# A change to a kernel

A Trainium2 kernel in raw Bass for eight cores. Each change is traced through the code before it is run; then its result is given, and at the end why.

## The inputs

From the reference program:

~~~python
D_MODEL = 1024
BATCH = 4
SEQ = 8192
DEPTH = 1
N_MEM = 256
HEAD_DIM = 64
N_ATTN_HEADS = 8
N_MEM_HEADS = 4
POOL_WINDOWS = (2, 4, 8, 16)
N_POOL_GROUPS = 4
POOL_GROUP_DIM = 64
D_ATTN = N_ATTN_HEADS * HEAD_DIM
D_POOL = N_POOL_GROUPS * POOL_GROUP_DIM
D_XMEM = N_MEM_HEADS * HEAD_DIM
D_MIX = D_ATTN + D_POOL + D_XMEM
D_IN = 3 * D_ATTN + D_POOL + D_XMEM
DILATED = ((128, 1), (512, 4), (2048, 16))
BLK = 128
D_FF = 4 * D_MODEL
EPS = 1e-6
kernel_name = 'hymba_dilated_pool_memory_layer'
def setup_inputs(seed: int = 0) -> dict:
    key = jax.random.key(seed)
    ks = jax.random.split(key, 13)
    def nrm(k, shape, fan_in):
        return jax.random.normal(k, shape, jnp.float32) * (fan_in ** -0.5)
    def gain(k, shape):
        return 1.0 + 0.1 * jax.random.normal(k, shape, jnp.float32)
    return {
        'x': jax.random.normal(ks[0], (BATCH, SEQ, D_MODEL), jnp.float32),
        'mem': jax.random.normal(ks[1], (BATCH, N_MEM, D_MODEL), jnp.float32),
        'g_mix': gain(ks[2], (DEPTH, D_MODEL)),
        'w_in': nrm(ks[3], (DEPTH, D_MODEL, D_IN), D_MODEL),
        'g_mem': gain(ks[4], (DEPTH, D_MODEL)),
        'w_mem_kv': nrm(ks[5], (DEPTH, D_MODEL, 2 * D_XMEM), D_MODEL),
        'w_pool': nrm(ks[6], (DEPTH, N_POOL_GROUPS, POOL_GROUP_DIM, POOL_GROUP_DIM), POOL_GROUP_DIM),
        'pool_scale': gain(ks[7], (DEPTH, D_POOL)),
        'w_out': nrm(ks[8], (DEPTH, D_MIX, D_MODEL), D_MIX),
        'g_ffn': gain(ks[9], (DEPTH, D_MODEL)),
        'w_ff1': nrm(ks[10], (DEPTH, D_MODEL, D_FF), D_MODEL),
        'w_ff2': nrm(ks[11], (DEPTH, D_FF, D_MODEL), D_FF),
        'g_final': gain(ks[12], (D_MODEL,)),
    }
~~~

## The kernel

This version passes the check below. Parts that the changes do not touch are left out, as marked.

~~~python
import math
import numpy as np
from contextlib import ExitStack
import concourse.bass as bass
import concourse.mybir as mybir
from concourse.bass_utils import run_bass_kernel_spmd
F32 = mybir.dt.float32
BF16 = mybir.dt.bfloat16
AF = mybir.ActivationFunctionType
ALU = mybir.AluOpType
D = 1024
SEQ = 8192
NB = 4
TOK = 512
NHALO = 4
NOWN = 8
NT = NHALO + NOWN
LAST = NT - 1
EPS = 1e-6
NRING = 3
KSLOTS = 2
NPB = 4
NBATCH = 24
P_V, P_K, P_Q, P_UM = 0, 1, 2, 3
P_WOUT = 4
P_FF1 = 6
P_FF2 = 14
P_KVM = 22
NPIECES = 23
G_MIX, G_FFN, G_FIN, G_MEM = 0, 1, 2, 3
SLOT = {P_V: 0, P_UM: 1, P_K: 2}
PROJ = {"v": P_V, "k": P_K, "q": P_Q, "u": P_UM}
KORD = (6, 7, 4, 5, 0, 1, 2, 3)
PARTS = ((0, 256), (256, 384), (384, 512))
NRAW = 8
class Signal:
    def __init__(self, sem, known):
        self.sem, self.known = sem, known
        self.value, self.after, self.passed = 0, {}, {}
    def up(self, event, by=1):
        self.value += by
        self.after[event] = self.value
        return self.sem, by
    def wait_ge(self, engine, event):
        value = self.known[event] if self.known else 1
        if self.passed.get(str(engine.engine), 0) < value:
            self.passed[str(engine.engine)] = value
            engine.wait_ge(self.sem, value)
    def wait_last(self, engine):
        engine.wait_ge(self.sem, max(self.known.values()) if self.known else 1)
def xbuf(j):
    return (1, 0, 2, 1, 0, 1)[j] if j <= NHALO + 1 else (j + 1) % 2
def merged(groups, side):
    side = sorted(side, key=lambda t: t[0])
    out, p = [], 0
    for s, g in enumerate(groups):
        while p < len(side) and side[p][0] <= s:
            out += side[p][1]
            p += 1
        out += g
    for _, g in side[p:]:
        out += g
    return out
# ... lines 64 to 83 left out
PIECES = ring_pieces()
POOL_STEPS = {True: 14, False: 10}
def pos_square(kind, j, at, pitch):
    return [(at + pitch * k, [("sq", kind, j, k)]) for k in range(8)]
def pos_norm(kind, j, at, pitch):
    return [(at + pitch * k, [("norm", kind, j, k)]) for k in range(8)]
def ends_pair(i):
    return i in (1, 3) or (i >= 4 and (i - 4) % 5 == 4)
def out_chunk(i):
    return 6 + i // 2 if i < 4 else (i - 4) // 5
def pos_attention(j, pitch, at=0):
    out = []
    for i in range(0, NBATCH, 2):
        p0 = at + pitch * i
        out.append((p0, [("front", j, i), ("front", j, i + 1)]))
        out.append((p0 + 2, [("back", j, i, "pool")]))
        out.append((p0 + (4 if ends_pair(i) else 3), [("back", j, i + 1, "pool")]))
        out += [(p0 + 4, [("shiftk", j, out_chunk(b))]) for b in (i, i + 1) if ends_pair(b) and i >= 4 and j < LAST]
    return out
def issues(order):
    out, n = [], 3
    for step in order:
# ... lines 106 to 116 left out
def halo_order():
    o = []
    for k in range(8):
        o.append(("chunk", 0, k))
        if k % 2 == 1:
            o.append(("stir", k, (5, 5, 3, 0)[k // 2]))
    o.append(("xload", "sp", 3, "h"))
    for q in range(4):
        o += [("castw", P_K, q, "act"), ("ksweep", 0, q)]
    o += [("castw", P_V, 0, "act"), ("castw", P_V, 1, "dve"), ("castw", P_V, 2, "act"), ("stat", "mix", 0),
          ("castw", P_V, 3, "dve"), ("column", 0)]
    o += [("kout", 0, ol) for ol in range(4)] + [("vsweep", 0, q) for q in range(4)] + [("vrest", 0)]
    o += [("chunk", 1, k) for k in range(8)] + [("xload", "sp", 4, "h")]
    o += [("vout", 0, b) for b in (3, 0, 1, 2)] + [("hput", 0)] + [("ksweep", 1, q) for q in range(4)]
    o += [("stat", "mix", 1), ("column", 1)] + [("kout", 1, ol) for ol in range(4)]
    o += [("chunk", 2, k) for k in range(8)] + [("vsweep", 1, q) for q in range(4)] + [("vrest", 1)]
    o += [("chunk", 3, k) for k in range(2)] + [("vout", 1, b) for b in (3, 0, 1, 2)] + [("hput", 1)]
    o += [("ksweep", 2, q) for q in range(3)] + [("stat", "mix", 2), ("column", 2), ("loadum",), ("ksweep", 2, 3)]
    o += [("chunk", 3, k) for k in range(2, 8)] + [("kout", 2, ol) for ol in range(4)]
    o += [("vsweep", 2, q) for q in range(4)] + [("stat", "mix", 3)] + [("norm", "mix", 3, k) for k in range(8)]
    o += [("vrest", 2), ("loadmem",)]
    o += [("vout", 2, b) for b in (3, 0, 1, 2)] + [("hput", 2)] + [("ksweep", 3, q) for q in range(4)]
    o += [("sq", "mix", 4, k) for k in range(4)] + [("kout", 3, 0), ("kout", 3, 1)]
    o += [("sq", "mix", 4, k) for k in range(4, 8)] + [("kout", 3, 2), ("kout", 3, 3)]
    o += [("vsweep", 3, q) for q in range(4)] + [("stat", "mix", 4), ("margin",)]
    o += [("norm", "mix", 4, k) for k in range(8)] + [("vrest", 3), ("xload", "sp", 5, "h")]
    o += [("vout", 3, b) for b in range(4)] + [("vread", 3), ("hget",)]
    return o
def first_projections():
    j = NHALO
    groups = [[("usweep", q)] for q in range(4)] + [[("proj", j, "v", b, 2)] for b in range(4)]
    groups[-1] = groups[-1] + [("vread", j)]
    groups += [[("proj", j, n, ol, 2)] for n in "kq" for ol in range(4)] + [[("mem", n)] for n in range(4)]
    side = [(8, [("writeback",)])]
    side += pos_square("mem", 0, 0, 0.3) + [(5, [("stat", "mem", 0)])] + pos_norm("mem", 0, 5.2, 0.3)
    side += pos_square("mix", j + 1, 7, 0.5) + [(15, [("stat", "mix", j + 1)])] + pos_norm("mix", j + 1, 15.3, 0.5)
    side += [(5.5 + 0.6 * n, [("pool", j, n)]) for n in range(POOL_STEPS[True] + 1)] + [(16.5, [("maps", j)])]
    return merged(groups, side) + [("xload", "pool", j, "r"), ("xload", "pool", j + 2, "h")]
def first_attention():
# ... lines 156 to 158 left out
    for name, ol in (("k", 0), ("k", 1), ("q", 0), ("k", 2), ("q", 1), ("k", 3)):
        left += [(0, ("proj", j, name, ol, 0)), (9 + 5 * ol, ("proj", j, name, ol, 1))]
    o, used, fronts, kept = [], 0, 0, None
    def fill(n):
        while n and left and fronts >= left[0][0]:
            step = left.pop(0)[1]
            if step[2] == "k" and step[4] == 1:
                o.append(("shiftk", NHALO, step[3]))
            o.append(step)
            n -= 1
# ... lines 169 to 194 left out
    first, last = j == NHALO, j == LAST
# ... lines 196 to 219 left out
    def release():
        now = list(held)
        held.clear()
        held.extend(("rawsq",) + g[1:] for g in now if g[0] == "scale")
        return now
# ... lines 225 to 239 left out
    first, last = j == NHALO, j == LAST
# ... lines 241 to 272 left out
def full_order():
    o = halo_order() + first_projections() + first_attention()
    for j in range(NHALO, NT):
        o += mix_order(j) + ffn_order(j)
    return issues(o)
def mm_banks(order):
    out, n = {}, 0
    for step in order:
# ... lines 281 to 284 left out
        elif name in ("mem", "wout", "ff1", "ff2part"):
# ... lines 286 to 297 left out
def score_banks(order):
    out, n = {}, 0
    for step in order:
        if step[0] in ("front", "maps") or step[:2] == ("stat", "ffn") and step[2] > NHALO:
            out[step] = n % 2
            n += 1
    return out
def square_buffers(order):
    out, n = {}, 0
    two = ["sq0", "sq1"]
    four = two + ["P0", "P1"]
    six = four + ["P2", "P3"]
    for step in order:
# ... lines 311 to 322 left out
def piece_end(step):
    name = step[0]
    if name == "wout" and step[2] % 4 == 3 or name == "ff1" and step[2] % 4 == 3:
        return step
    if name == "ff2" and step[3] % 2 == 1 and step[4] == 1:
        return step[:4]
    if name == "proj" and step[4] and step[3] == 3:
        return step[:4]
    return None
def emit(nc, known):
    order = full_order()
    MM, SC, SQB = mm_banks(order), score_banks(order), square_buffers(order)
    PIECE = {}
    for n, (pi, j, _, _) in enumerate(PIECES[3:], 3):
        PIECE[pi, j] = n
    def din(name, shape, dtype=F32):
        return nc.dram_tensor(name, shape, dtype, kind="ExternalInput").ap()
    xh = din("xh", [NHALO + NOWN, 128, 8, TOK])
    xr = din("xr", [NOWN, 128, 8, TOK])
# ... lines 342 to 344 left out
    cE1 = din("cE1", [128, 8, 2, 128], BF16)
    cE4 = din("cE4", [128, 8, 2, 128], BF16)
    cM16 = din("cM16", [96, 3, 8, 32], BF16)
    cwpool = din("cwpool", [128, 2, 128])
    csm = din("csm", [128, 8])
    cpc = din("cpc", [128, 2, 16])
    outd = nc.dram_tensor("out", [NOWN, 128, 8, TOK], F32, kind="ExternalOutput").ap()
    sc = nc.dram_tensor("wscratch", [NPIECES, 128, 4096], BF16).ap()
    vs = nc.dram_tensor("vscratch", [3, TOK, 768], BF16).ap()
    vsh = nc.dram_tensor("hscratch", [NHALO - 1, TOK, 768], BF16).ap()
    signals = {}
    with ExitStack() as es:
        def sb(name, shape, dtype):
            return es.enter_context(nc.sbuf_tensor(name, shape, dtype))
        def psum(name, shape, dtype):
            return es.enter_context(nc.psum_tensor(name, shape, dtype))
        def signal(name):
            signals[name] = Signal(es.enter_context(nc.semaphore(name)), known.get(name))
            return signals[name]
        ring = [sb(f"ring{i}", [128, 4096], BF16) for i in range(NRING)]
        KT = sb("KT", [128, 4, KSLOTS * TOK], BF16)
        Vd1 = sb("Vd1", [128, 5, 4 * 192], BF16)
        Vd4 = sb("Vd4", [128, KSLOTS, 4, 4 * 192], BF16)
        K16 = sb("K16", [128, 4, 16, 3, 32], BF16)
        V16 = sb("V16", [128, 16, 4 * 192], BF16)
        Q = sb("Q", [128, 4, 16, 32], BF16)
        QM = sb("QM", [128, 2, TOK], BF16)
        U = sb("U", [128, 2, 16 + TOK], F32)
# ... lines 373 to 378 left out
        X = [sb(f"X{i}", [128, 8, TOK], F32) for i in range(2)]
# ... lines 380 to 405 left out
        half = [scb[i // 2][:, i % 2, :] for i in range(4)]
# ... lines 407 to 413 left out
        RAW = ["P0", "P1", "P2", "P3", "rt0", "rt1", "sq0", "sq1"]
        thirds = [sq[0][:].bitcast(BF16)[:, 0:TOK], sq[0][:].bitcast(BF16)[:, TOK:2 * TOK], sq[1][:].bitcast(BF16)[:, 0:TOK]]
        xq_in = [[signal(f"xq{i}_{h}") for h in range(4)] for i in range(2)]
        x_in = {(q, i, h): signal(f"x_{q}{i}_{h}") for q in ("sp", "pool") for i in range(3) for h in range(2)
                if q == "sp" or i < 2}
        staged_in = {P_K: [signal(f"stk{h}") for h in range(4)], P_V: [signal(f"stv{h}") for h in range(4)]}
        ring_in = [signal(f"ring_in{s}") for s in range(NRING)]
        ring_cast = [signal(f"ring_cast{s}") for s in range(NRING)]
        ring_back = [signal(f"ring_back{s}") for s in range(NRING)]
        q_in, q_back, kvm_in, mem_in = signal("q_in"), signal("q_back"), signal("kvm_in"), signal("mem_in")
        const_in, gc_in, csm_in, cpc_in = signal("const_in"), signal("gc_in"), signal("csm_in"), signal("cpc_in")
        col_in = [signal(f"col_in{i}") for i in range(2)]
        v_out = {q: [signal(f"v_out_{q}{b}") for b in range(4)] for q in ("sp", "pool")}
        v_in = {q: [signal(f"v_in_{q}{i}") for i in range(2)] for q in ("sp", "pool")}
        v16_in, hput_in = signal("v16_in"), [signal(f"hput{i}") for i in range(NHALO - 1)]
        stored = [[signal(f"stored{i}_{h}") for h in range(2)] for i in range(2)]
        last_io = [signal(f"last{k}") for k in range(8)]
        keyed, valued_h, summed_pe = signal("halo_keys"), signal("halo_values"), signal("norm_sums")
        margined, used_u = signal("halo_u"), signal("first_u")
        mm_done, scored, weighed, mapped = signal("mm_done"), signal("scored"), signal("weighed"), signal("mapped")
        gained_a, squared, rooted, copied_a = signal("gained_a"), signal("squared"), signal("rooted"), signal("copied_a")
        cast_a, exped, denom, relued = signal("cast_a"), signal("exped"), signal("denom"), signal("relued")
        raw_sq, split_a, y_pooled = signal("raw_sq"), signal("split_a"), signal("y_pooled")
        gained_v, summed, normed, copied_v = signal("gained_v"), signal("summed"), signal("normed"), signal("copied_v")
        cast_v, masked, numer, resid = signal("cast_v"), signal("masked"), signal("numer"), signal("resid")
        relu_sq, scaled, split_v, pooled = signal("relu_sq"), signal("scaled"), signal("split_v"), signal("pooled")
        set_v, v_copied, finished, y_last = signal("set_v"), signal("v_copied"), signal("finished"), signal("y_last")
        filled, y_mixed, shifted = signal("filled"), signal("y_mixed"), signal("shifted")
        pe, act, dve, pool, sp = nc.tensor, nc.scalar, nc.vector, nc.gpsimd, nc.sync
        queue = {"sp": sp, "pool": pool, "act": act}
        back_of = {P_V: (ring_back[0], P_V), P_UM: (ring_back[1], P_UM), P_K: (ring_back[2], P_K), P_Q: (q_back, P_Q)}
        back_of |= {pi: (ring_back[n % NRING], n) for n, (pi, _, _, back) in enumerate(PIECES) if back}
        def h_of(j):
            return h2T if j <= NHALO + 1 and j % 2 == 1 else hT
        def tokens(kind, j):
            return PARTS[j] if kind == "part" else (0, 256) if kind == "mem" else (0, TOK)
        def acc_of(kind, j):
            lo, hi = tokens(kind, j)
            if kind == "mem":
                return val[:, lo:hi]
            return (acc[j % 2] if kind == "mix" and j <= NHALO + 1 else acc[1] if kind in ("fin", "part") else acc[0])[:, lo:hi]
        def x_of(kind, j):
            lo, hi = tokens(kind, j)
            if kind == "mem":
                return memf
            return X[LAST % 2][:, :, lo:hi] if kind == "part" else X[xbuf(j)] if kind == "mix" else X[j % 2]
        def x_landed(engine, j, k):
            if j <= 1:
                xq_in[xbuf(j)][k // 2].wait_ge(engine, ("h", j))
            else:
                x_in["sp" if j <= NHALO + 1 else "pool", xbuf(j), k // 4].wait_ge(engine, ("h", j))
        def h_ready(j, k):
            if j < NHALO - 1:
                (gained_a if k % 2 == 0 else gained_v).wait_ge(pe, ("mix", j, k))
            else:
                normed.wait_ge(pe, ("mix", j, k))
        def landed(n):
            (ring_in if PIECES[n][2] else ring_cast)[n % NRING].wait_ge(pe, n)
        def slot_free(engine, n, ended):
            mm_done.wait_ge(engine, ended)
            old = PIECES[n - NRING][0]
            if n < 2 * NRING or PIECES[n - NRING][3]:
                back_of[old][0].wait_ge(engine, back_of[old][1])
        def has_terms(kind, j):
            return kind == "mix" and j > NHALO + 1 or kind == "ffn" and NHALO < j < LAST
# ... lines 479 to 508 left out
        def tensor_program():
            free = {}
            def take(*banks):
                for bank in banks:
                    for done, event in free.pop(bank, ()):
                        done.wait_ge(pe, event)
            def product(out, lhs, rhs, k, n):
                return pe.matmul(out, lhsT=lhs, rhs=rhs, start=k == 0, stop=k == n - 1)
            def halo_tokens(j, k, b):
                t = h_of(j)[:, k, :]
                return t.rearrange("p (a s) -> p a s", s=4)[:, :, b] if j < NHALO - 1 else t[:, b * 128:(b + 1) * 128]
            def halo_values(j, ks, bs):
# ... lines 521 to 523 left out
                for k in ks:
                    (cast_v if k // 2 % 2 else cast_a).wait_ge(pe, (P_V, k // 2))
                    h_ready(j, k)
                    for b in bs:
# ... lines 528 to 533 left out
            def a_ready(j, f):
                if j in (NHALO, LAST) and f < NRAW:
                    raw_sq.wait_ge(pe, (j, f))
                else:
                    relu_sq.wait_ge(pe, (j, f))
            for step in order:
# ... lines 540 to 545 left out
                elif name == "ksweep":
                    _, j, q = step
                    w = ring[SLOT[P_K]][:].rearrange("p (k c) -> p k c", k=8)
                    for k in (2 * q, 2 * q + 1):
                        cast_a.wait_ge(pe, (P_K, k // 2))
                        h_ready(j, k)
                        for ol in range(4):
# ... lines 553 to 651 left out
                elif name == "front":
# ... lines 653 to 655 left out
                    if i < 4:
                        copied_a.wait_ge(pe, ("mem", 3))
                        (copied_v if j == NHALO + 1 else copied_a).wait_ge(pe, ("u", j, 2 + i // 2))
                    else:
                        pr = (i - 4) // 5
                        (copied_v if j == NHALO + 1 else copied_a).wait_ge(pe, ("k", j, pr))
                        copied_a.wait_ge(pe, ("q", j, pr))
                        if i == 8 and j > NHALO:
                            shifted.wait_ge(pe, (j - 1, 3))
                    for c0, nc_, l, q in bt["qk"]:
                        for hh in range(2):
# ... lines 667 to 675 left out
                elif name == "back":
                    _, j, i, _ = step
                    bt, P = batch(j, i), Pbuf[i % NPB]
                    if i >= 4:
                        filled.wait_ge(pe, "last")
                        n = (i - 4) % 5
                        if n < 2 and j == NHALO + 1:
                            v_copied.wait_ge(pe, 3)
                        elif n < 2:
                            copied_a.wait_ge(pe, ("v", j, 3))
                            if j == NHALO:
                                set_v.wait_ge(pe, ("v", j, 3))
                        elif n == 2:
                            v_in["sp" if j <= NHALO + 1 else "pool"][j % 2].wait_ge(pe, j)
                            if j == NHALO:
                                v_in["sp"][(j - 1) % 2].wait_ge(pe, j - 1)
                        elif n == 4:
                            v16_in.wait_ge(pe, j - 2)
                        masked.wait_ge(pe, (j, i))
                    else:
                        set_v.wait_ge(pe, "vmA")
                        exped.wait_ge(pe, (j, i))
                    n = len(bt["pv"])
                    for hh in range(2):
                        if bt["first"]:
                            take(f"ob{hh}")
                        v0, by_residue = bt["v0"] + 64 * hh, ob[hh][:].rearrange("p (r i) -> p r i", r=16)
# ... lines 703 to 727 left out
                elif name == "wout":
# ... lines 729 to 733 left out
                    for m, k in enumerate(KORD):
# ... lines 735 to 738 left out
                        else:
                            y_mixed.wait_ge(pe, (j, k))
                        ins = product(mm[b][:], w[:, k, (d % 4) * 128:(d % 4) * 128 + 128], yT[:, k, :], m, 8)
                    ins.then_inc(*mm_done.up(step))
# ... lines 743 to 795 left out
        def scalar_program():
# ... lines 797 to 802 left out
            def square(kind, j, k):
                buf, (lo, hi) = SQB[kind, j, k], tokens(kind, j)
                for done, event in free.get(buf, ()):
                    done.wait_ge(act, event)
                act.activation(out=wide[buf][:, 0:hi - lo], in_=x_of(kind, j)[:, k, :], func=AF.Square).then_inc(
                    *squared.up((kind, j, k)))
                if (kind, j, k) != ("part", len(PARTS) - 1, 7):
                    free[buf] = [(summed, (kind, j, max(k, 1)))]
            for step in order:
# ... lines 812 to 835 left out
                elif name == "split" and step[3] % 2 == 0:
# ... lines 837 to 840 left out
                    else:
                        split_v.wait_ge(act, (kind, j, 1))
                    act.copy(out=thirds[n // 2], in_=acc_of(kind, j)).then_inc(*split_a.up((kind, j, n)))
                elif name == "stat":
                    _, kind, j = step
# ... lines 846 to 859 left out
                elif name == "column":
                    j = step[1]
                    rooted.wait_ge(act, ("mix", j))
                    if j == 2:
                        copied_a.wait_ge(act, ("v", 0, 2))
                    act.dma_start(out=colr[j % 2][:], in_=acc_of("mix", j)[0:1, :].rearrange("o (a s) -> o a s", s=4)
                                  ).then_inc(*col_in[j % 2].up(j, 16))
                elif name == "castw" and step[3] == "act":
                    _, pi, h, _ = step
                    staged_in[pi][h].wait_ge(act, pi)
                    act.copy(out=ring[SLOT[pi]][:, 1024 * h:1024 * h + 1024], in_=staged[pi][h]).then_inc(
                        *cast_a.up((pi, h)))
                elif name == "kout" and step[1] == NHALO - 1:
                    _, j, ol = step
                    keyed.wait_ge(act, (j, ol))
                    act.copy(out=KT[:, ol, j % KSLOTS * TOK:(j % KSLOTS + 1) * TOK], in_=half[ol]).then_inc(*copied_a.up(("k", j, ol)))
                elif name == "vout":
                    _, j, b = step
                    bank = (ob[0], ob[1], mm[1], mm[0])[b][:].rearrange("p (c s d) -> p c s d", c=4, s=2)
                    valued_h.wait_ge(act, (j, b))
                    if j < NHALO - 1:
                        col_in[j % 2].wait_ge(act, j)
                        if j == 2:
                            hput_in[0].wait_ge(act, 0)
                        act.activation(out=Vd4[:, j % 2, b, :].rearrange("p (c s d) -> p c s d", c=4, s=3)[:, :, 0::2, :],
                                       in_=bank, func=AF.Copy, scale=colr[j % 2][:, b:b + 1]).then_inc(
                            *copied_a.up(("v", j, b)))
                    else:
                        act.copy(out=Vd1[:, (4 * j + b) % 5, :].rearrange("p (c s d) -> p c s d", c=4, s=3)[:, :, 0::2, :],
                                 in_=bank).then_inc(*copied_a.up(("v", j, b)))
                elif name == "usweep" and step[1] == 3:
                    for ol in range(4):
                        used_u.wait_ge(act, ol)
# ... lines 893 to 895 left out
                        else:
                            ins = act.copy(out=QM[:, ol - 2, :].rearrange("p (r c) -> p r c", r=16),
                                           in_=half[ol].rearrange("p (c r) -> p r c", r=16))
                        ins.then_inc(*copied_a.up(("u", NHALO, ol)))
                elif name == "proj" and step[4]:
                    _, j, what, i, _ = step
                    bank = mm[MM[step[:4]]]
                    if what == "v" and j != NHALO + 1:
# ... lines 904 to 908 left out
                        act.copy(out=Vd1[:, (4 * j + i) % 5, :].rearrange("p (c s d) -> p c s d", c=4, s=3)[:, :, 0::2, :],
                                 in_=bank[:].rearrange("p (c s d) -> p c s d", c=4, s=2)).then_inc(*copied_a.up((what, j, i)))
                    elif what == "k" and j != NHALO + 1:
                        mm_done.wait_ge(act, step[:4])
                        s = j % KSLOTS
                        if j > NHALO:
                            shifted.wait_ge(act, (j - 1, i))
                        act.copy(out=KT[:, i, s * TOK:(s + 1) * TOK], in_=bank[:]).then_inc(*copied_a.up((what, j, i)))
                    elif what == "q":
                        mm_done.wait_ge(act, step[:4])
                        act.copy(out=Q[:, i, :, :], in_=bank[:].rearrange("p (c r) -> p r c", r=16)).then_inc(
                            *copied_a.up((what, j, i)))
                    elif what == "u" and i > 1 and j != NHALO + 1:
                        mm_done.wait_ge(act, step[:4])
                        act.copy(out=QM[:, i - 2, :].rearrange("p (r c) -> p r c", r=16),
                                 in_=bank[:].rearrange("p (c r) -> p r c", r=16)).then_inc(*copied_a.up((what, j, i)))
                elif name == "mem":
                    n = step[1]
                    bank = mm[MM[step]][:, 0:256]
                    mm_done.wait_ge(act, step)
                    if n < 2:
                        act.copy(out=kmT[:, n, :], in_=bank).then_inc(*copied_a.up(step))
                    else:
                        set_v.wait_ge(act, "vmA")
                        act.copy(out=vmA[:, n - 2, :].rearrange("p (c s d) -> p c s d", c=2, s=3)[:, :, 0::2, :],
                                 in_=bank.rearrange("p (c s d) -> p c s d", c=2, s=2)).then_inc(*copied_a.up(step))
                elif name == "front":
                    _, j, i = step
# ... lines 937 to 1001 left out
        def vector_program():
# ... lines 1003 to 1022 left out
            for step in order:
                name = step[0]
                if name == "chunk":
                    _, j, k = step
                    if j < NHALO - 1 and k % 2 == 1:
# ... lines 1028 to 1031 left out
                        dve.tensor_scalar(out=h_of(j)[:, k, :], in0=X[xbuf(j)][:, k, :], scalar1=gc[:, G_MIX, k:k + 1],
                                          scalar2=None, op0=ALU.mult).then_inc(*gained_v.up(("mix", j, k)))
                    add_square("mix", j, k)
                elif name == "sq":
# ... lines 1036 to 1042 left out
                elif name == "castw" and step[3] == "dve":
                    _, pi, h, _ = step
                    staged_in[pi][h].wait_ge(dve, pi)
                    dve.tensor_copy(out=ring[SLOT[pi]][:, 1024 * h:1024 * h + 1024], in_=staged[pi][h]).then_inc(
                        *cast_v.up((pi, h)))
                elif name == "kout" and step[1] < NHALO - 1:
                    _, j, ol = step
                    keyed.wait_ge(dve, (j, ol))
                    rooted.wait_ge(dve, ("mix", j))
                    dve.tensor_tensor(out=K16[:, ol, :, j, :], in0=acc_of("mix", j).rearrange("p (i r) -> p r i", r=16),
                                      in1=half[ol].rearrange("p (i r) -> p r i", r=16), op=ALU.mult).then_inc(
                        *copied_v.up(("k", j, ol)))
                elif name == "margin":
                    set_v.wait_ge(dve, "U")
                    margined.wait_ge(dve, 1)
                    for ol in range(2):
                        dve.tensor_copy(out=U[:, ol, 0:16], in_=half[1][:, 16 * ol:16 * ol + 16]).then_inc(
                            *copied_v.up(("margin", ol)))
                elif name == "norm":
                    _, kind, j, k = step
# ... lines 1063 to 1069 left out
                    dve.scalar_tensor_tensor(out=out, in0=x, scalar=gc[:, g, k:k + 1], in1=acc_of(kind, j), op0=ALU.mult,
                                             op1=ALU.mult).then_inc(*normed.up((kind, j, k)))
                elif name == "proj" and step[4]:
                    _, j, what, i, _ = step
                    bank = mm[MM[step[:4]]]
                    if what == "v" and j == NHALO:
                        copied_a.wait_ge(dve, (what, j, i))
                        dve.memset(Vd1[:, (4 * j + i) % 5, :].rearrange("p (c s d) -> p c s d", c=4, s=3)[:, :, 1, :],
                                   1.0).then_inc(*set_v.up((what, j, i)))
# ... lines 1079 to 1084 left out
                    elif what == "k" and j == NHALO + 1:
                        s = j % KSLOTS
                        mm_done.wait_ge(dve, step[:4])
                        shifted.wait_ge(dve, (j - 1, i))
                        dve.tensor_copy(out=KT[:, i, s * TOK:(s + 1) * TOK], in_=bank[:]).then_inc(*copied_v.up((what, j, i)))
                    elif what == "u" and i < 2:
# ... lines 1091 to 1101 left out
                elif name == "front" and step[2] >= 4:
# ... lines 1103 to 1105 left out
                    P = Pbuf[i % NPB][0:bt["keys"]].rearrange("p h (a q) -> p h a q", a=a)
                    const_in.wait_ge(dve, "all")
                    exped.wait_ge(dve, (j, i))
                    dve.tensor_tensor(out=P, in0=P, in1=m, op=ALU.mult).then_inc(*masked.up((j, i)))
                elif name == "back" and ends_pair(step[2]):
                    _, j, i, e = step
# ... lines 1112 to 1118 left out
                    if e == "dve":
                        denom.wait_ge(dve, (j, i))
                        numer.wait_ge(dve, (j, i, 1))
                        dve.tensor_tensor(out=yT[:, ch, :], in0=val[:], in1=den[:], op=ALU.mult).then_inc(*y_last.up((j, ch)))
                    y_before = (y_last if e == "dve" else y_mixed, (j, ch))
                elif name == "pool":
# ... lines 1125 to 1131 left out
                elif name == "gain" and step[2] % 2 == 1:
                    _, j, d = step
                    resid.wait_ge(dve, ("wout", j, d))
                    dve.tensor_scalar(out=hT[:, d, :], in0=X[j % 2][:, d, :], scalar1=gc[:, G_FFN, d:d + 1], scalar2=None,
                                      op0=ALU.mult).then_inc(*gained_v.up(("raw", j, d)))
                elif name == "scale":
                    _, j, f = step
                    r = wide[RAW[f]]
                    relued.wait_ge(dve, (j, f))
                    rooted.wait_ge(dve, ("ffn", j))
                    dve.tensor_tensor(out=r, in0=r, in1=acc_of("ffn", j), op=ALU.mult).then_inc(*scaled.up((j, f)))
                elif name == "asq":
                    _, j, f = step
# ... lines 1145 to 1147 left out
                    if j == NHALO and f < 16:
                        for b in range(4):
                            v_out["sp"][b].wait_ge(dve, NHALO + 1)
                    dve.tensor_tensor(out=aT[:, f % 16, :], in0=r, in1=r, op=ALU.mult).then_inc(*relu_sq.up((j, f)))
                elif name == "ff2" and step[4]:
                    _, j, h, d, _ = step
# ... lines 1154 to 1162 left out
                elif name == "finish":
# ... lines 1164 to 1168 left out
                    dve.tensor_tensor(out=x, in0=x, in1=acc_of("part", i).unsqueeze(1).to_broadcast([128, k1 - k0, hi - lo]),
                                      op=ALU.mult).then_inc(*finished.up((i, k0)))
        def pool_step(j, n):
            W = 16 + TOK
# ... lines 1173 to 1175 left out
            if n == 0:
                csm_in.wait_ge(dve, "scales")
                for ol in range(2):
                    (copied_a if j == NHALO else copied_v).wait_ge(dve, ("u", j, ol))
                if j == NHALO:
                    copied_v.wait_ge(dve, ("margin", 1))
# ... lines 1182 to 1214 left out
        def load_x(q, j, kind, h):
# ... lines 1216 to 1230 left out
            source = xh[j] if kind == "h" else xr[j - NHALO]
            queue[q].dma_start(out=X[i][:, 4 * h:4 * h + 4, :], in_=source[:, 4 * h:4 * h + 4, :]).then_inc(
                *x_in[q, i, h].up((kind, j), 16))
        def put_v(q, j, b):
            e = queue[q]
            if j >= NHALO + 2:
                v16_in.wait_ge(e, j - 3)
            if j in (NHALO, NHALO + 1):
                set_v.wait_ge(e, ("v", j, b))
            else:
                copied_a.wait_ge(e, ("v", j, b))
            source = vt[:, b, :] if j == NHALO + 1 else Vd1[:, (4 * j + b) % 5, :]
            e.dma_start(out=vs[j % 3][b * 128:(b + 1) * 128, :], in_=source).then_inc(*v_out[q][b].up(j, 16))
        def get_v(q, j):
            e = queue[q]
            for b in range(4):
                v_out[q][b].wait_ge(e, j)
            if j > NHALO:
                weighed.wait_ge(e, (j - 1, NBATCH - 1, 1))
            else:
                hput_in[j - 2].wait_ge(e, j - 2)
            e.dma_start(out=Vd4[:, j % KSLOTS, :, :].rearrange("p r e -> p (r e)"),
                        in_=vs[j % 3].rearrange("(c r) e -> c (r e)", r=4)).then_inc(*v_in[q][j % 2].up(j, 16))
        def far_values(j):
            source = vs[j % 3] if j >= NHALO - 1 else vsh[j]
            pool.dma_start(out=V16[32 * (j % 3):32 * (j % 3) + 32, :, :].rearrange("p r e -> p (r e)"),
                           in_=source.rearrange("(i r) e -> i (r e)", r=16)).then_inc(*v16_in.up(j, 16))
        def gpsimd_program():
            ended = None
            csm_in.wait_ge(pool, "scales")
            for s in range(2):
                for r in range(4):
                    pool.tensor_copy(out=Vd4[:, s, r, :].rearrange("p (c s d) -> p c s d", c=4, s=3)[:, :, 1, :],
                                     in_=csm_t[:, 0:1].unsqueeze(1).to_broadcast([128, 4, 64])).then_inc(
                        *filled.up((s, r)))
            for b in range(4):
                pool.tensor_copy(out=Vd1[:, (4 * (NHALO - 1) + b) % 5, :].rearrange("p (c s d) -> p c s d", c=4, s=3)[:, :, 1, :],
                                 in_=csm_t[:, 0:1].unsqueeze(1).to_broadcast([128, 4, 64])).then_inc(
                    *filled.up("last" if b == 3 else ("d1", b)))
            for step in order:
# ... lines 1271 to 1277 left out
                    squared.wait_ge(pool, ("mix", 2, 7))
                    gained_a.wait_ge(pool, ("mix", 2, 6))
                    gained_v.wait_ge(pool, ("mix", 2, 7))
                    pool.dma_start(out=aT_lo, in_=wall[P_Q]).then_inc(*q_in.up(P_Q, 16))
                    pool.dma_start(out=aT_hi, in_=wall[P_KVM]).then_inc(*kvm_in.up(P_KVM, 16))
                    pool.dma_start(out=wpool[:], in_=cwpool).then_inc(*const_in.up("pool map", 16))
                    pool.dma_start(out=E1[:], in_=cE1).then_inc(*const_in.up("near masks", 16))
                    pool.dma_start(out=E4[:], in_=cE4).then_inc(*const_in.up("middle masks", 16))
                    pool.dma_start(out=M16[:], in_=cM16).then_inc(*const_in.up("all", 16))
                elif name == "hget":
                    cast_v.wait_ge(pool, (P_V, 3))
                    cast_a.wait_ge(pool, (P_V, 2))
                    for j in range(NHALO - 1):
                        hput_in[j].wait_ge(pool, j)
                        far_values(j)
                elif name == "shiftk":
                    _, j, pr = step
                    scored.wait_ge(pool, (j, 4 + 5 * pr + 4))
                    pool.tensor_copy(out=K16[:, pr, :, (j - 1) % 3, :],
                                     in_=KT[:, pr, (j - 1) % 2 * TOK:((j - 1) % 2 + 1) * TOK].rearrange("p (i r) -> p r i", r=16)
                                     ).then_inc(*shifted.up((j, pr)))
                elif name == "shift":
                    j = step[1]
                    weighed.wait_ge(pool, (j, NBATCH - 1, 1))
                    far_values(j - 1)
                elif name == "xload" and step[1] == "pool":
                    for h in range(2):
# ... lines 1305 to 1307 left out
                elif name == "back" and ends_pair(step[2]) and step[3] == "pool":
# ... lines 1309 to 1315 left out
                    numer.wait_ge(pool, (j, i, 1))
                    pool.tensor_tensor(out=yT[:, ch, :], in0=val[:], in1=den[:], op=ALU.mult).then_inc(*y_mixed.up((j, ch)))
                elif name == "issue" and not PIECES[step[1]][2]:
                    n = step[1]
# ... lines 1320 to 1330 left out
        def sync_program():
            ended = None
            for h in range(4):
                sp.dma_start(out=X[xbuf(0)][:, 2 * h:2 * h + 2, :], in_=xh[0][:, 2 * h:2 * h + 2, :]).then_inc(
                    *xq_in[xbuf(0)][h].up(("h", 0), 16))
            for pi in (P_K, P_V):
# ... lines 1337 to 1339 left out
            for h in range(4):
                sp.dma_start(out=X[xbuf(1)][:, 2 * h:2 * h + 2, :], in_=xh[1][:, 2 * h:2 * h + 2, :]).then_inc(
                    *xq_in[xbuf(1)][h].up(("h", 1), 16))
            for h in range(2):
                sp.dma_start(out=X[xbuf(2)][:, 4 * h:4 * h + 4, :], in_=xh[2][:, 4 * h:4 * h + 4, :]).then_inc(
                    *x_in["sp", xbuf(2), h].up(("h", 2), 16))
            sp.dma_start(out=cpc_t[:], in_=cpc).then_inc(*cpc_in.up("counts", 16))
            for step in order:
                name = step[0]
                ended = piece_end(step) or ended
                if name == "xload" and step[1] == "sp":
                    if step[2] == NHALO + 1:
                        ring_cast[SLOT[P_UM]].wait_ge(sp, P_UM)
                    for h in range(2):
                        load_x("sp", step[2], step[3], h)
                elif name == "vout" and step[1] == NHALO - 1:
                    filled.wait_ge(sp, "last")
                    put_v("sp", NHALO - 1, step[2])
                elif name == "proj" and step[4] and step[2] == "v" and step[1] <= NHALO + 1:
                    put_v("sp", step[1], step[3])
                elif name == "hput":
                    j = step[1]
                    copied_a.wait_ge(sp, ("v", j, 2))
                    filled.wait_ge(sp, "last")
                    sp.dma_start(out=vsh[j].rearrange("(c r) e -> c (r e)", r=4),
                                 in_=Vd4[:, j % 2, :, :].rearrange("p r e -> p (r e)")).then_inc(*hput_in[j].up(j, 16))
                elif name == "vread" and step[1] <= NHALO + 1:
                    get_v("sp", step[1])
                elif name == "writeback":
                    mm_done.wait_ge(sp, ("proj", NHALO, "v", 3))
                    for pi in (P_V, P_K, P_UM):
                        s = SLOT[pi]
                        sp.dma_start(out=sc[pi], in_=ring[s][:]).then_inc(*ring_back[s].up(pi, 16))
                    q_in.wait_ge(sp, P_Q)
                    sp.dma_start(out=sc[P_Q], in_=aT_lo).then_inc(*q_back.up(P_Q, 16))
# ... lines 1375 to 1403 left out
def build_nc():
    known = emit(bass.Bass("TRN2", target_bir_lowering=False), {})
    nc = bass.Bass("TRN2", target_bir_lowering=False)
    assert emit(nc, known) == known
    return nc
def _consts():
# ... lines 1410 to 1416 left out
    for h in range(8):
# ... lines 1418 to 1422 left out
        for back in range(2):
            rel = 32 * back + c // 4 - a // 4
            E4[:, h, 1 - back, :] += np.where((a % 4 == c % 4) & (rel >= 0), np.exp(-sd * np.maximum(rel, 0.0)), 0.0)
        for turn in range(3):
            rel = 32 * ((turn - g - 2) % 3 + 2) + q - i
            ok = (rel >= 0) & (rel <= 128)
            M16[:, turn, h, :] = np.where(ok, np.exp(-sd * np.where(ok, rel, 0.0)), 0.0)
    E1 = E1.reshape(128, 8, 2, 8, 16).transpose(0, 1, 2, 4, 3).reshape(128, 8, 2, 128)
    E4 = E4[:, :, ::-1].reshape(128, 8, 2, 32, 4).transpose(0, 1, 2, 4, 3).reshape(128, 8, 2, 128)
    return [np.ascontiguousarray(t.astype(np.float32)) for t in (E1, E4, M16)]
def _feature_major(t, perm):
    n = t.shape[0] // TOK
    t = t.reshape(n, TOK, 8, 128)
    if perm:
        t = t.reshape(n, TOK // 16, 16, 8, 128).transpose(0, 2, 1, 3, 4).reshape(n, TOK, 8, 128)
    return np.ascontiguousarray(t.transpose(0, 3, 2, 1))
def _unpack(o):
    n = o.shape[0]
    t = o.transpose(0, 3, 2, 1).reshape(n, 16, TOK // 16, D).transpose(0, 2, 1, 3)
    return np.ascontiguousarray(t).reshape(n * TOK, D)
def _prepare_inputs(x, mem, g_mix, w_in, g_mem, w_mem_kv, w_pool, pool_scale, w_out, g_ffn, w_ff1, w_ff2, g_final):
    f = lambda a: np.ascontiguousarray(np.asarray(a, dtype=np.float32))
    x, mem = f(x), f(mem)
    E1, E4, M16 = _consts()
    gcol = np.stack([f(g).reshape(8, 128).T for g in (g_mix[0], g_ffn[0], g_final, g_mem[0])], axis=1)
    wi, wo, w1, w2 = f(w_in)[0], f(w_out)[0], f(w_ff1)[0], f(w_ff2)[0]
    def piece_k(w):
        return w.reshape(8, 128, 512).transpose(1, 0, 2).reshape(128, 4096)
# ... lines 1451 to 1470 left out
    for core in range(8):
        b, half = core // 2, core % 2
        xh = np.zeros(((NHALO + NOWN) * TOK, D), np.float32)
# ... lines 1474 to 1477 left out
        csm = np.zeros((128, 8), np.float32)
        csm[:, 0] = float(half)
        cpc = np.ones((128, 2, 16), np.float32)
        for ch in range(2):
            csm[:, 1 + ch] = ps[ch * 128:(ch + 1) * 128]
            for hf in range(2):
                w = wins[2 * ch + hf]
                csm[64 * hf:64 * hf + 64, 3 + ch] = 1.0 / w
                if half == 0:
                    t = np.arange(16)
                    cpc[64 * hf:64 * hf + 64, ch, :] = (w / np.minimum(t + 1, w))[None, :]
        m = dict(shared)
        m.update(xh=_feature_major(xh, False), xr=_feature_major(xh[NHALO * TOK:], True),
                 memd=np.ascontiguousarray(mem[b].reshape(256, 8, 128).transpose(2, 1, 0)), csm=csm, cpc=cpc)
        in_maps.append(m)
    return in_maps
_NC_CACHE = {}
def kernel(x, mem, g_mix, w_in, g_mem, w_mem_kv, w_pool, pool_scale, w_out, g_ffn, w_ff1, w_ff2, g_final):
    in_maps = _prepare_inputs(x, mem, g_mix, w_in, g_mem, w_mem_kv, w_pool, pool_scale, w_out, g_ffn, w_ff1, w_ff2,
                              g_final)
    if "nc" not in _NC_CACHE:
        _NC_CACHE["nc"] = build_nc()
    nc = _NC_CACHE["nc"]
    res = run_bass_kernel_spmd(nc, in_maps, core_ids=list(range(8)))
    out = np.zeros((NB, SEQ, D), np.float32)
    for core in range(8):
        b, half = core // 2, core % 2
        out[b, half * (SEQ // 2):(half + 1) * (SEQ // 2)] = _unpack(res.results[core]["out"])
    return out
~~~

## The check

Each version is built for the chip and then run in the instruction-level simulator with its race detector on. The run must end, and the outputs must be finite and agree with the reference within bounds. A version can fail by a data race, a semaphore race, a deadlock, NaN or inf, wrong values, a read of memory that it has not written, or a refusal by the build. The simulator fills memory that was never written with NaN and refuses most reads of bytes that still belong to an earlier tile.

## Change 1, to the kernel above

~~~diff
--- before.py
+++ after.py
@@ -127,20 +127,20 @@
           ("castw", P_V, 3, "dve"), ("column", 0)]
     o += [("kout", 0, ol) for ol in range(4)] + [("vsweep", 0, q) for q in range(4)] + [("vrest", 0)]
     o += [("chunk", 1, k) for k in range(8)] + [("xload", "sp", 4, "h")]
-    o += [("vout", 0, b) for b in (3, 0, 1, 2)] + [("hput", 0)] + [("ksweep", 1, q) for q in range(4)]
+    o += [("vout", 0, b) for b in (3, 0, 1, 2)] + [("spread", 0)] + [("ksweep", 1, q) for q in range(4)]
     o += [("stat", "mix", 1), ("column", 1)] + [("kout", 1, ol) for ol in range(4)]
     o += [("chunk", 2, k) for k in range(8)] + [("vsweep", 1, q) for q in range(4)] + [("vrest", 1)]
-    o += [("chunk", 3, k) for k in range(2)] + [("vout", 1, b) for b in (3, 0, 1, 2)] + [("hput", 1)]
-    o += [("ksweep", 2, q) for q in range(3)] + [("stat", "mix", 2), ("column", 2), ("loadum",), ("ksweep", 2, 3)]
+    o += [("chunk", 3, k) for k in range(2)] + [("vout", 1, b) for b in (3, 0, 1, 2)]
+    o += [("ksweep", 2, q) for q in range(3)] + [("stat", "mix", 2), ("column", 2), ("loadum",), ("spread", 1), ("ksweep", 2, 3)]
     o += [("chunk", 3, k) for k in range(2, 8)] + [("kout", 2, ol) for ol in range(4)]
     o += [("vsweep", 2, q) for q in range(4)] + [("stat", "mix", 3)] + [("norm", "mix", 3, k) for k in range(8)]
     o += [("vrest", 2), ("loadmem",)]
-    o += [("vout", 2, b) for b in (3, 0, 1, 2)] + [("hput", 2)] + [("ksweep", 3, q) for q in range(4)]
+    o += [("vout", 2, b) for b in (3, 0, 1, 2)] + [("spread", 2)] + [("ksweep", 3, q) for q in range(4)]
     o += [("sq", "mix", 4, k) for k in range(4)] + [("kout", 3, 0), ("kout", 3, 1)]
     o += [("sq", "mix", 4, k) for k in range(4, 8)] + [("kout", 3, 2), ("kout", 3, 3)]
     o += [("vsweep", 3, q) for q in range(4)] + [("stat", "mix", 4), ("margin",)]
     o += [("norm", "mix", 4, k) for k in range(8)] + [("vrest", 3), ("xload", "sp", 5, "h")]
-    o += [("vout", 3, b) for b in range(4)] + [("vread", 3), ("hget",)]
+    o += [("vout", 3, b) for b in range(4)] + [("vread", 3)]
     return o
 def first_projections():
     j = NHALO
@@ -351,7 +351,6 @@
     outd = nc.dram_tensor("out", [NOWN, 128, 8, TOK], F32, kind="ExternalOutput").ap()
     sc = nc.dram_tensor("wscratch", [NPIECES, 128, 4096], BF16).ap()
     vs = nc.dram_tensor("vscratch", [3, TOK, 768], BF16).ap()
-    vsh = nc.dram_tensor("hscratch", [NHALO - 1, TOK, 768], BF16).ap()
     signals = {}
     with ExitStack() as es:
         def sb(name, shape, dtype):
@@ -425,7 +424,7 @@
         col_in = [signal(f"col_in{i}") for i in range(2)]
         v_out = {q: [signal(f"v_out_{q}{b}") for b in range(4)] for q in ("sp", "pool")}
         v_in = {q: [signal(f"v_in_{q}{i}") for i in range(2)] for q in ("sp", "pool")}
-        v16_in, hput_in = signal("v16_in"), [signal(f"hput{i}") for i in range(NHALO - 1)]
+        v16_in = signal("v16_in")
         stored = [[signal(f"stored{i}_{h}") for h in range(2)] for i in range(2)]
         last_io = [signal(f"last{k}") for k in range(8)]
         keyed, valued_h, summed_pe = signal("halo_keys"), signal("halo_values"), signal("norm_sums")
@@ -438,7 +437,7 @@
         cast_v, masked, numer, resid = signal("cast_v"), signal("masked"), signal("numer"), signal("resid")
         relu_sq, scaled, split_v, pooled = signal("relu_sq"), signal("scaled"), signal("split_v"), signal("pooled")
         set_v, v_copied, finished, y_last = signal("set_v"), signal("v_copied"), signal("finished"), signal("y_last")
-        filled, y_mixed, shifted = signal("filled"), signal("y_mixed"), signal("shifted")
+        filled, y_mixed, shifted, spread = signal("filled"), signal("y_mixed"), signal("shifted"), [signal(f"spread{i}") for i in range(NHALO - 1)]
         pe, act, dve, pool, sp = nc.tensor, nc.scalar, nc.vector, nc.gpsimd, nc.sync
         queue = {"sp": sp, "pool": pool, "act": act}
         back_of = {P_V: (ring_back[0], P_V), P_UM: (ring_back[1], P_UM), P_K: (ring_back[2], P_K), P_Q: (q_back, P_Q)}
@@ -690,7 +689,11 @@
                             if j == NHALO:
                                 v_in["sp"][(j - 1) % 2].wait_ge(pe, j - 1)
                         elif n == 4:
-                            v16_in.wait_ge(pe, j - 2)
+                            if j == NHALO:
+                                for s in spread:
+                                    s.wait_ge(pe, 3)
+                            else:
+                                v16_in.wait_ge(pe, j - 2)
                         masked.wait_ge(pe, (j, i))
                     else:
                         set_v.wait_ge(pe, "vmA")
@@ -880,7 +883,7 @@
                     if j < NHALO - 1:
                         col_in[j % 2].wait_ge(act, j)
                         if j == 2:
-                            hput_in[0].wait_ge(act, 0)
+                            spread[0].wait_ge(act, 3)
                         act.activation(out=Vd4[:, j % 2, b, :].rearrange("p (c s d) -> p c s d", c=4, s=3)[:, :, 0::2, :],
                                        in_=bank, func=AF.Copy, scale=colr[j % 2][:, b:b + 1]).then_inc(
                             *copied_a.up(("v", j, b)))
@@ -1049,8 +1052,9 @@
                     _, j, ol = step
                     keyed.wait_ge(dve, (j, ol))
                     rooted.wait_ge(dve, ("mix", j))
-                    dve.tensor_tensor(out=K16[:, ol, :, j, :], in0=acc_of("mix", j).rearrange("p (i r) -> p r i", r=16),
-                                      in1=half[ol].rearrange("p (i r) -> p r i", r=16), op=ALU.mult).then_inc(
+                    dve.tensor_tensor(out=K16[:, ol, :, j, :].rearrange("p (b y) i -> p y i b", b=4),
+                                      in0=acc_of("mix", j).rearrange("p (y i b) -> p y i b", y=4, b=4),
+                                      in1=half[ol].rearrange("p (y i b) -> p y i b", y=4, b=4), op=ALU.mult).then_inc(
                         *copied_v.up(("k", j, ol)))
                 elif name == "margin":
                     set_v.wait_ge(dve, "U")
@@ -1248,13 +1252,12 @@
             if j > NHALO:
                 weighed.wait_ge(e, (j - 1, NBATCH - 1, 1))
             else:
-                hput_in[j - 2].wait_ge(e, j - 2)
+                spread[j - 2].wait_ge(e, 3)
             e.dma_start(out=Vd4[:, j % KSLOTS, :, :].rearrange("p r e -> p (r e)"),
                         in_=vs[j % 3].rearrange("(c r) e -> c (r e)", r=4)).then_inc(*v_in[q][j % 2].up(j, 16))
         def far_values(j):
-            source = vs[j % 3] if j >= NHALO - 1 else vsh[j]
             pool.dma_start(out=V16[32 * (j % 3):32 * (j % 3) + 32, :, :].rearrange("p r e -> p (r e)"),
-                           in_=source.rearrange("(i r) e -> i (r e)", r=16)).then_inc(*v16_in.up(j, 16))
+                           in_=vs[j % 3].rearrange("(i r) e -> i (r e)", r=16)).then_inc(*v16_in.up(j, 16))
         def gpsimd_program():
             ended = None
             csm_in.wait_ge(pool, "scales")
@@ -1284,12 +1287,6 @@
                     pool.dma_start(out=E1[:], in_=cE1).then_inc(*const_in.up("near masks", 16))
                     pool.dma_start(out=E4[:], in_=cE4).then_inc(*const_in.up("middle masks", 16))
                     pool.dma_start(out=M16[:], in_=cM16).then_inc(*const_in.up("all", 16))
-                elif name == "hget":
-                    cast_v.wait_ge(pool, (P_V, 3))
-                    cast_a.wait_ge(pool, (P_V, 2))
-                    for j in range(NHALO - 1):
-                        hput_in[j].wait_ge(pool, j)
-                        far_values(j)
                 elif name == "shiftk":
                     _, j, pr = step
                     scored.wait_ge(pool, (j, 4 + 5 * pr + 4))
@@ -1357,12 +1354,14 @@
                     put_v("sp", NHALO - 1, step[2])
                 elif name == "proj" and step[4] and step[2] == "v" and step[1] <= NHALO + 1:
                     put_v("sp", step[1], step[3])
-                elif name == "hput":
+                elif name == "spread":
                     j = step[1]
+                    filled.wait_ge(sp, "last")
+                    cast_v.wait_ge(sp, (P_V, 3))
                     copied_a.wait_ge(sp, ("v", j, 2))
-                    filled.wait_ge(sp, "last")
-                    sp.dma_start(out=vsh[j].rearrange("(c r) e -> c (r e)", r=4),
-                                 in_=Vd4[:, j % 2, :, :].rearrange("p r e -> p (r e)")).then_inc(*hput_in[j].up(j, 16))
+                    for y in range(4):
+                        sp.dma_start(out=V16[32 * j:32 * j + 32, y::4, :], in_=Vd4[32 * y:32 * y + 32, j % 2, :, :]).then_inc(
+                            *spread[j].up(y, 16))
                 elif name == "vread" and step[1] <= NHALO + 1:
                     get_v("sp", step[1])
                 elif name == "writeback":
@@ -1433,8 +1432,10 @@
 def _feature_major(t, perm):
     n = t.shape[0] // TOK
     t = t.reshape(n, TOK, 8, 128)
-    if perm:
+    if perm == "residues":
         t = t.reshape(n, TOK // 16, 16, 8, 128).transpose(0, 2, 1, 3, 4).reshape(n, TOK, 8, 128)
+    elif perm == "halo":
+        t = t.reshape(n, TOK // 16, 4, 4, 8, 128).transpose(0, 3, 1, 2, 4, 5).reshape(n, TOK, 8, 128)
     return np.ascontiguousarray(t.transpose(0, 3, 2, 1))
 def _unpack(o):
     n = o.shape[0]
@@ -1487,7 +1488,9 @@
                     t = np.arange(16)
                     cpc[64 * hf:64 * hf + 64, ch, :] = (w / np.minimum(t + 1, w))[None, :]
         m = dict(shared)
-        m.update(xh=_feature_major(xh, False), xr=_feature_major(xh[NHALO * TOK:], True),
+        far = (NHALO - 1) * TOK
+        m.update(xh=np.concatenate([_feature_major(xh[:far], "halo"), _feature_major(xh[far:], "")]),
+                 xr=_feature_major(xh[NHALO * TOK:], "residues"),
                  memd=np.ascontiguousarray(mem[b].reshape(256, 8, 128).transpose(2, 1, 0)), csm=csm, cpc=cpc)
         in_maps.append(m)
     return in_maps
~~~

### Trace

1. The diff, hunk by hunk.
- `halo_order`: `hput` becomes `spread`. Step 1 moves behind `("loadum",)`, and `("hget",)` goes.
- DRAM `vsh` goes, `hput_in[0..2]` go, and `spread[0..2]` are new semaphores.
- PE `back`, n == 4: tile 4 waits for all `spread`; later tiles wait on `v16_in`.
- ACT `vout` j = 2 waits for `spread[0]`.
- DVE `kout`: new order of K16 writes and of the two reads (acc, `half[ol]`).
- `get_v` waits on `spread[j - 2]`; `far_values` reads only `vs`.
- Pool: the `hget` block goes, with its `cast_v`, `cast_a` and `hput_in` waits.
- SP `spread`: four SBUF-to-SBUF DMAs from Vd4 to V16.
- Host: halo tiles 0..2 get the order `"halo"`.

2. Host order. `reshape(n, 32, 4, 4, ...)` names token t = 16i + 4y + b. `transpose(0, 3, 1, 2, 4, 5)` gives (b, i, y), so the position is 128b + 4i + y. Token 0 sits at 0, token 1 at 128, token 4 at 1, token 16 at 4. `far` = 1536 rows, so 3 tiles are permuted. The other 9 pass `""`, which meets neither branch and stays in natural order. The concatenation is 12 tiles, as `xh` declares.

3. Do values land at the right residue? `halo_tokens` for j < 3 takes positions 4a + s at index s. Position 128b + 4i + y has s = y and a = 32b + i. So Vd4[32b + i, j%2, y] holds token 16i + 4y + b, residue r = 4y + b. The spread loop's variable (call it g) is the partition group, hence b: source `Vd4[32g:32g+32, j%2, m]` goes to `V16[32j + i, g + 4m]`. With m = y this is r = 4y + b. First trip g = 0: r = 0, 4, 8, 12. Last, g = 3: 3, 7, 11, 15. `far_values` puts row 16i + r at partition 32(j%3) + i, index r, which is the same layout. The order is right.

4. Is the scale still matched? `column` rearranges `acc_of("mix", j)[0:1, :]` by `(a s)`, s = 4, and `vout` takes `colr[:, b:b+1]`. Both index positions just as `halo_tokens` does, and the sums of squares are per position.

5. Keys. Inputs: position = 128y' + 4i + b', with y' and b' the names in the code, so y' is the true b and b' is the true y. The wanted residue is 4b' + y'. The output `"p (b y) i -> p y i b"` has r = 4b' + y'. Example: position 129 (y' = 1, i = 0, b' = 1) is true b = 1, y = 1, token 5; r = 4 + 1 = 5. All three operands are [128, 4, 32, 4]. The output steps are 96, 1, 384, three free dims; the Trainium skill's page on DVE operands gives a tensor_tensor three 3-D patterns. The two inputs run contiguously. Only `half[ol]` is a score PSUM half as before, and which tensor holds `acc` is left out, but its placement does not change. Legal.

6. Does anything else read the permuted tiles 0..2 by natural position? `kout` below 3 writes only K16; `vout` below 3 writes only Vd4. The middle dilation takes tile 3 from `vs` by `get_v`, tile 3 is not permuted, and `put_v` for it is untouched. The margin belongs to the U of the own tiles' neighbour; the exact line that computes it is left out, but `halo_order` places it after tile 3's sweeps.

7. Does the spread DMA read Vd4 complete? `vout` runs b = 3, 0, 1, 2, and SP waits `copied_a ("v", j, 2)`, the last. The ones columns: Pool fills both s for four r, then Vd1, and `filled "last"` closes that. All 768 columns, ones included, go to V16, as they did through `vsh`.

8. Do V16's bytes still hold something when they are written earlier than before? The removed `hget` waited `cast_v (P_V, 3)` and `cast_a (P_V, 2)`, which suggests that the staged P_V lies there; the allocation lines are left out. SP waits the first by name. The second: `halo_values` waits `(cast_v if k // 2 % 2 else cast_a)` for `(P_V, k // 2)` on PE, `valued_h` follows, and `copied_a ("v", j, 2)` follows that on ACT, whose queue also ran that cast earlier. So a wait chain carries it. Other residents of V16 cannot be seen.

9. Semaphore counts. Each `spread[j].up(y, 16)` runs to 64 at event 3, and every printed wait names event 3. The DMA page of the Trainium skill warns that an intermediate sum on a shared semaphore says nothing about which transfer landed; here the wait is for the full total of all four. No intermediate value is used.

10. Do the four DMAs collide? For one j they write the same 32 partitions at residues g, g+4, g+8, g+12, which are disjoint 1536-byte rows. Both sides lead with partitions, [32, 4, 768] each; later dims step inside the partition's row. Across j the partitions differ: 0..31, 32..63, 64..95.

11. Reuse of Vd4. Slot 0: `vout` 2 overwrites tile 0 after ACT's wait on `spread[0]`. Slot 1: `get_v(3)` waits `spread[1]`. Slot 0 again: `get_v(4)` waits `spread[2]`. All three readers are closed.

12. Readers of V16. PE at j = 4, n = 4 waits all three. At j = 5 it waits `v16_in` event 3, which `("shift", 4)` raises through `far_values(3)`; at j = 11, event 9. `put_v` at j = 6 asks event 3, which exists. Event 2 is now gone, and no printed line asks for it. The overwrite by `far_values(3)` follows `weighed (4, 23, 1)`, which PE raises after its spread waits, so the write-after-write is ordered through PE.

13. Pool lost its `hput_in` and cast waits. Does a later Pool write lean on them? `shiftk` waits `scored`, `shift` waits `weighed`, the yT product waits `numer`; `load_x` and the ring issues are partly left out, so nothing there can be claimed.

14. Deadlock? On SP, spread 0 follows `xload 4`, and spreads 1 and 2 come before `xload 5`. Moving spread 1 crosses no printed SP step. ACT's wait at `vout` 2 needs spread 0, whose own waits are for `vout` 0, fills and casts, all earlier. `issues` and the bank functions are partly left out; the printed parts name neither `hput` nor `hget`.

15. Python names: four targets and four values in the `filled, ...` line; the loop name `s` in `tensor_program` is local. `vsh` and `hput_in` have no printed use left.

16. Weighing. No fault was found. The riskiest access is the early write of V16 over staged weights, closed by `cast_v.wait_ge(sp, (P_V, 3))` together with `copied_a.wait_ge(sp, ("v", j, 2))`. The permutations agree for keys, values and scales. The remaining risk lies in unseen aliases of V16 and unseen uses of removed events. The forecast is a pass.

Verdict before the run: it passes the check (chance of passing: 87 in 100).

### Result

The version passed the check.

## Why change 1 passed

A near version failed with a data race:

~~~text
RaceCondition: Serialization hazard (Pool instruction with Q7 core 0 reading SBUF partitions 32-47 then Pool instruction with Q7 core 2 reading SBUF partitions 32-47): the earlier instruction is Pool instruction #34 and engine Pool is only synchronized with Pool instructions through #20 when the current instruction issues; two Q7 cores both reading, or both writing, the same 16 SBUF partitions at the same time can corrupt data and hang the Pool engine (seen on trn2 hardware). Make the Pool engine wait for the earlier instruction's completion before it issues the current one.
Earlier instruction:
[cut]
~~~

From that version to this one (the hunks that bear on the fault; 4 others are left out):

~~~diff
--- before.py
+++ after.py
@@ -1287,12 +1288,4 @@
                     pool.dma_start(out=E4[:], in_=cE4).then_inc(*const_in.up("middle masks", 16))
                     pool.dma_start(out=M16[:], in_=cM16).then_inc(*const_in.up("all", 16))
-                elif name == "spread":
-                    j = step[1]
-                    filled.wait_ge(pool, "last")
-                    cast_v.wait_ge(pool, (P_V, 3))
-                    copied_a.wait_ge(pool, ("v", j, 2))
-                    for y in range(4):
-                        pool.tensor_copy(out=V16[32 * j:32 * j + 32, y::4, :],
-                                         in_=Vd4[32 * y:32 * y + 32, j % 2, :, :]).then_inc(*spread.up((j, y)))
                 elif name == "shiftk":
                     _, j, pr = step
@@ -1362,4 +1355,12 @@
                 elif name == "proj" and step[4] and step[2] == "v" and step[1] <= NHALO + 1:
                     put_v("sp", step[1], step[3])
+                elif name == "spread":
+                    j = step[1]
+                    filled.wait_ge(sp, "last")
+                    cast_v.wait_ge(sp, (P_V, 3))
+                    copied_a.wait_ge(sp, ("v", j, 2))
+                    for y in range(4):
+                        sp.dma_start(out=V16[32 * j:32 * j + 32, y::4, :], in_=Vd4[32 * y:32 * y + 32, j % 2, :, :]).then_inc(
+                            *spread[j].up(y, 16))
                 elif name == "vread" and step[1] <= NHALO + 1:
                     get_v("sp", step[1])
~~~

The easy break was where the regrouping runs. It moves `Vd4[32 * y:32 * y + 32, j % 2, :, :]` to partitions starting at `32 * j`. In this version that is an `sp.dma_start`, so no Pool core reads it. The Pool compute lines that are printed start at partition 0.

In the near version it was a `pool.tensor_copy`. The cores are counted from the operand's start, so the copy with y = 1 reads partitions 32-47 with core 0. An operand starting at partition 0 reads them with core 2. The message names that pair of cores, with Pool instruction #34 as the earlier one and Pool synchronized only through #20. The later instruction is cut; likely a Pool operation over all partitions, such as `shiftk` or the `yT` product. The rule is the message's. The GPSIMD page agrees that consecutive Pool instructions are no barrier between cores.

The move makes completions DMA counts, so each tile gets its own `spread[j]`, waited for at its full 64. The data order holds: token 16i + 4y + b lies at 128b + 4i + y, and group g with index m reaches residue g + 4m. `cast_v.wait_ge(sp, (P_V, 3))` and `copied_a.wait_ge(sp, ("v", j, 2))` precede the first V16 write.

The trace in hindsight. The forecast was right. Steps 3 and 9 to 12 decided it: residues, the 64 count per tile, disjoint rows, and reuse of Vd4 and V16. The trace did not ask what the Pool cores would do with the same copy, but this version has no such copy. Step 8 rests on left-out allocation lines for what shares V16's bytes; step 6 on the left-out margin code; steps 13 and 14 on `load_x`, `issues` and the unprinted handling of `loadum`. The pass settles those doubts for the simulator only; no chip run is shown.

To carry over. When a partition-moving copy is put on an engine, check on Pool which core reads and which core writes each group of 16 partitions, counted from the operand's start, against every Pool instruction with another start that no wait or drain separates from it. When it becomes several DMAs, wait only for the full count, with a semaphore per batch in flight where the batches are waited for separately.
